# A change to a kernel

A Trainium2 kernel in raw Bass. Each change is traced through the code before it is run; then its result is given, and at the end why.

## The inputs

From the reference program:

~~~python
D_MODEL = 1024
BATCH = 1
SEQ = 256
DEPTH = 2
PLE_DIM = 256
N_EVEN = (DEPTH + 1) // 2
N_ODD = DEPTH // 2
D_FF = 2816
NORM_EPS = 1e-6
LN_EPS = 1e-5
GM_CHUNK = 128
GM_HEADS = 8
GM_HEAD_DIM = 128
GM_WIDTH = GM_HEADS * GM_HEAD_DIM
SSD_HEAD_DIM = 64
SSD_HEADS = 16
SSD_INNER = SSD_HEADS * SSD_HEAD_DIM
SSD_GROUPS = 2
SSD_STATE = 128
SSD_CONV = 4
SSD_CHUNK = 128
SSD_CONV_CH = SSD_INNER + 2 * SSD_GROUPS * SSD_STATE
HYB_IN = 2 * GM_WIDTH + SSD_INNER + SSD_CONV_CH + SSD_HEADS
HYB_OUT = GM_WIDTH + SSD_INNER
MLA_HEADS = 16
MLA_NOPE = 128
MLA_ROPE = 64
MLA_V = 128
MLA_Q_LORA = 256
MLA_KV_LORA = 128
MLA_QK = MLA_NOPE + MLA_ROPE
MLA_IN = MLA_Q_LORA + MLA_KV_LORA + MLA_ROPE
ROPE_BASE = 10000.0
ATTN_BLOCK = 128
kernel_name = "hybrid_gmlp_ssd_mla_macaron"
~~~

The reference program's inputs, by name, type and shape:

~~~text
x: float32 [1, 256, 1024]
p: float32 [2, 1, 256, 256]
positions: int32 [1, 256]
ffn1_pre_g: float32 [2, 1024]
ffn1_w_in: float32 [2, 1024, 5632]
ffn1_w_down: float32 [2, 2816, 1024]
ffn1_post_g: float32 [2, 1024]
mix_pre_g: float32 [2, 1024]
mix_post_g: float32 [2, 1024]
ffn2_pre_g: float32 [2, 1024]
ffn2_w_in: float32 [2, 1024, 5632]
ffn2_w_down: float32 [2, 2816, 1024]
ffn2_post_g: float32 [2, 1024]
ple_pre_g: float32 [2, 1024]
ple_w_gate: float32 [2, 1024, 1024]
ple_w_proj: float32 [2, 256, 1024]
ple_post_g: float32 [2, 1024]
hyb_w_in: float32 [1, 1024, 4624]
gm_ln_g: float32 [1, 1024]
gm_ln_b: float32 [1, 1024]
gm_w_s: float32 [1, 8, 128, 128]
gm_b_s: float32 [1, 8, 128]
ssd_conv_w: float32 [1, 4, 1536]
ssd_conv_b: float32 [1, 1536]
ssd_dt_bias: float32 [1, 16]
ssd_a_log: float32 [1, 16]
ssd_d: float32 [1, 16]
ssd_norm_g: float32 [1, 1024]
hyb_w_out: float32 [1, 2048, 1024]
mla_w_in: float32 [1, 1024, 448]
mla_q_norm_g: float32 [1, 256]
mla_kv_norm_g: float32 [1, 128]
mla_w_uq: float32 [1, 256, 3072]
mla_w_ukv: float32 [1, 128, 4096]
mla_w_out: float32 [1, 2048, 1024]
~~~

## The kernel

This version passes the check below. Parts that the changes do not touch are left out, as marked.

~~~python
from contextlib import ExitStack
import numpy as np
import concourse.bass as bass
from concourse import mybir
D = 1024
SEQ = 256
P = 128
D_FF = 2816
PLE = 256
BANK = 512
UNIT = 2048
RING = 3
KT = D // P
EPS = 1e-6
LN_EPS = 1e-5
CHUNK = 512
FULL = D_FF // CHUNK
FFN_UNITS = 33
GM_W = 1024
SSD_IN = 1024
CONV_CH = 1536
HEADS = 16
NOPE, ROPE, VD = 128, 64, 128
Q_LORA, KV_LORA = 256, 128
SCALE = float((NOPE + ROPE) ** -0.5)
ROPE_BASE = 10000.0
NEG = -1.0e30
STAGES = [("ffn", 0), ("hyb", 0), ("ffn", 1), ("ple", 0), ("ffn", 2), ("mla", 0), ("ffn", 3), ("ple", 1)]
N_UNITS = {"ffn": FFN_UNITS, "hyb": 26, "ple": 5, "mla": 15}
def hybrid_trunk(nc, stages, a, out):
    f32, f32r, bf16, i32 = mybir.dt.float32, mybir.dt.float32r, mybir.dt.bfloat16, mybir.dt.int32
    ALU = mybir.AluOpType
    ACT = mybir.ActivationFunctionType
    first = {}
    n_units = 0
    for s, (kind, _) in enumerate(stages):
        first[s] = n_units
        n_units += N_UNITS[kind]
    NS = len(stages)
    ctx = ExitStack()
    with ctx:
        base = 16512
        at = [base]
        def place(name, shape, dt=f32, offset=None):
            size = int(np.prod(shape[1:])) * (2 if dt == bf16 else 4)
            if offset is None:
                offset = at[0]
                at[0] += (size + 31) // 32 * 32
            return nc.alloc_sbuf_tensor_at(name, shape, dt, offset=offset)
        raw = place("raw", [P, RING, UNIT])
        WH = place("WH", [P, RING, UNIT], f32r)
        WL = place("WL", [P, RING, UNIT], f32r)
        x_at = at[0]
        XH = place("XH", [P, KT, SEQ], f32r)
        XL = place("XL", [P, KT, SEQ], f32r)
        c_at = at[0]
        CH = place("CH", [P, 16, SEQ], f32r)
        CL = place("CL", [P, 16, SEQ], f32r)
        h = place("h", [P, 2, D])
        PG = place("PG", [P, D])
        QG = place("QG", [P, D])
        hn_at = at[0]
        hn = place("hn", [P, 2, D])
        junk = place("junk", [P, 2, D])
        ident = place("ident", [P, P])
        zeros = place("zeros", [P, BANK], bf16)
        stat = place("stat", [P, 128])
        nhalf = place("nhalf", [P, 8])
        tri = place("tri", [P, P])
# ... lines 70 to 84 stand in the diff
        p_lo = place("p_lo", [P, 2, SEQ], f32r, offset=c_at + 8192 + 4096)
        PS = ctx.enter_context(nc.psum_tensor("PS", [P, 8, BANK], f32))
        A, B, C, T = 0, 1, 2, 3
        def acc(t):
            return PS[:, 4 + 2 * t:6 + 2 * t, :]
        sems = {}
        def sem(name):
            if name not in sems:
# ... lines 93 to 99 stand in the diff
        chains = {"dve_chain": 0, "pool_chain": 0}
        def link(eng, name, ins):
            chains[name] += 1
            ins.then_inc(sem(name), 1)
            eng.wait_ge(sem(name), chains[name])
        def unit_at(n, k, step):
            return n if k is None else k * step + n
        def load_unit(sp, n, k=None, step=0):
            if n >= RING:
                sp.wait_ge(sem("w_hi"), unit_at(n - RING + 1, k, step))
                sp.wait_ge(sem("w_lo"), unit_at(n - RING + 1, k, step))
            if k is None:
                src = a["stream"][n, :, :]
            else:
                src = a["stream"][bass.ds(k * step + n, 1), :, :].rearrange("a p n -> (a p) n")
            sp.dma_start(raw[:, n % RING, :], src).then_inc(sem(f"raw{n % RING}"), 16)
        def split_hi(act, n, k=None, step=0):
# ... lines 117 to 119 left out
            act.wait_ge(sem(f"raw{n % RING}"), rounds if k is None else k * (16 * step // RING) + rounds)
            if n >= RING:
                act.wait_ge(sem("w_used"), unit_at(n - RING + 1, k, step))
            act.activation(WH[:, n % RING, :], raw[:, n % RING, :], ACT.Copy).then_inc(sem("w_hi"), 1)
        def split_lo(dve, n, k=None, step=0):
            if n >= n_units:
                return
            dve.wait_ge(sem("w_hi"), unit_at(n + 1, k, step))
            dve.tensor_tensor(WL[:, n % RING, :], raw[:, n % RING, :], WH[:, n % RING, :],
                              ALU.subtract).then_inc(sem("w_lo"), 1)
        def splitter(eng, split):
            done = [0]
            def split_to(n):
                while done[0] <= n:
                    split(eng, done[0])
                    done[0] += 1
            return done, split_to
        def whole(tile, n):
            return tile[:, n % RING, :]
        def product(pe, out_ap, xh, xl, wh, wl, start, stop):
            pe.matmul(out_ap, xh, wh, start=start, stop=False)
            pe.matmul(out_ap, xl, wh, start=False, stop=False)
            return pe.matmul(out_ap, xh, wl, start=False, stop=stop)
        def tok(t):
            return slice(t * P, (t + 1) * P)
        def lagged(units):
            units = list(units)
            order = [(units[0], 0)]
# ... lines 148 to 154 stand in the diff
            for c in range(2):
                for q in range(2):
# ... lines 157 to 168 stand in the diff
        SQ, RS = 0, 1
        POST_RS, POST_SQ = 2, 3
        def post_factor(s):
# ... lines 172 to 198 stand in the diff
            h_ready(act, s, t)
            act.activation(junk[:, t, :], h[:, t, :], ACT.Square, scale=1.0 / 32, accum_out=col(s, t, SQ))\
               .then_inc(sem("pre_sq"), 1)
# ... lines 202 to 239 stand in the diff
            for a_ in range(2):
                pe.wait_ge(sem("hn_done"), 4 * s + 2 * t + a_ + 1)
                for q in range(4):
                    kt = 4 * a_ + q
                    ins = pe.transpose(PS[:, x_bank(s, t, a_), q * P:(q + 1) * P], hn[:, t, kt * P:(kt + 1) * P],
                                       ident[:, :])
                ins.then_inc(sem("x_tr"), 1)
        def x_there(pe, s, t, a_):
            pe.wait_ge(sem("x_lo"), 4 * s + 2 * t + a_ + 1)
        def x_half(tile, t, a_):
            return tile[:, 4 * a_:4 * a_ + 4, tok(t)]
        def x_psum(s, t, a_):
            return PS[:, x_bank(s, t, a_), :].rearrange("p (k n) -> p k n", n=P)
        def x_high(act, s, t):
            for a_ in range(2):
                act.wait_ge(sem("x_tr"), 4 * s + 2 * t + a_ + 1)
                act.activation(x_half(XH, t, a_), x_psum(s, t, a_), ACT.Copy).then_inc(sem("x_hi"), 1)
        def x_low(dve, s, t):
            for a_ in range(2):
                dve.wait_ge(sem("x_hi"), 4 * s + 2 * t + a_ + 1)
                dve.tensor_tensor(x_half(XL, t, a_), x_psum(s, t, a_), x_half(XH, t, a_), ALU.subtract)\
# ... lines 261 to 267 stand in the diff
                return
            split_to(m + 1)
            x_high(act, s, 0)
            if s:
                post_square(act, s - 1, 1)
            pre_square(act, s, 0)
# ... lines 274 to 304 stand in the diff
                pool.wait_ge(sem("pre_sq"), 2 * s + t + 1)
                inverse_rms(pool, s, t)
            if s:
                pool.wait_ge(sem("post_y"), 4 * s)
            pool.dma_start(PG[:, :], a["post_g"][s, :].partition_broadcast(P)).then_inc(sem("pg"), 16)
            if s + 1 < NS:
                pool.wait_ge(sem("hn_done"), 4 * s + 4)
                pool.dma_start(QG[:, :], a["pre_g"][s + 1, :].partition_broadcast(P)).then_inc(sem("qg"), 16)
        def ffn_chunk_pe(pe, f, s, g, c, k=None, half=False):
# ... lines 314 to 320 left out
            width = CHUNK // 2 if half else CHUNK
            units = 1 if half else 2
            per = KT // units
            pairs = [(j, t) for j in range(2 * units) for t in range(2)]
            for j, t in lagged(range(4)) if start else pairs:
                up, part = j // units, j % units
# ... lines 327 to 329 left out
                pe.wait_ge(sem("w_lo"), unit_at(n + 1, k, 6))
                wh = whole(WH, n).rearrange("p (k n) -> p k n", k=per)
                wl = whole(WL, n).rearrange("p (k n) -> p k n", k=per)
                if start and not up:
                    x_there(pe, s, t, part)
                if up and part == 0 and t == 0 and not start:
                    pe.wait_ge(sem("h_lo"), n1(1))
                if up and part == 0 and t == 1:
                    pe.wait_ge(sem("silu"), n2(0))
                bank = (C, A)[t] if up else (A, B)[t]
                for q in range(per):
                    kt = part * per + q
                    ins = product(pe, PS[:, bank, 0:width], XH[:, kt, tok(t)], XL[:, kt, tok(t)],
                                  wh[:, q, :], wl[:, q, :], kt == 0, kt == KT - 1)
                if t == 1:
                    ins.then_inc(sem("w_used"), 1)
# ... lines 346 to 354 stand in the diff
            for q in range(kts):
                for t in range(2):
                    ins = pe.transpose(PS[:, C + q // 2, (q % 2) * SEQ + t * P:(q % 2) * SEQ + (t + 1) * P],
                                       act_h[:, t, q * P:(q + 1) * P], ident[:, :])
            ins.then_inc(sem("h_tr"), 1)
        def ffn_pe(pe, s):
            f, u = stages[s][1], first[s]
# ... lines 362 to 365 left out
            with pe.Fori(0, FULL - 1) as k:
                n2, n1 = ffn_chunk_pe(pe, f, s, u + 4, 1, k)
                for j in range(2):
                    for t in range(2):
                        ffn_down_pe(pe, u + 8, j, t, k)
                ffn_transpose_pe(pe, n2)
            g = u + 4 + 6 * (FULL - 1)
            n2, n1 = ffn_chunk_pe(pe, f, s, g, FULL, half=True)
            ffn_down_pe(pe, g + 2, 0, 0)
            ffn_down_pe(pe, g + 2, 1, 0)
# ... lines 376 to 384 stand in the diff
            else:
                eng.wait_ge(sem("w_used"), unit_at(n + 1, k, 6))
        def ffn_silu(act, s, f, c, n, k=None, width=CHUNK):
            for t in range(2):
                v = 12 * f + 2 * c + t + 1
                ffn_product_done(act, "gate", f, c, t, n, k)
                if c == 0:
                    act.wait_ge(sem("pre_rs"), 2 * s + t + 1)
                if v > 2:
                    act.wait_ge(sem("acted"), v - 2 if k is None else k * 2 + (v - 2))
                act.activation(sg[:, t, 0:width], PS[:, (A, B)[t], 0:width], ACT.Silu, scale=col(s, t, RS))\
# ... lines 396 to 400 left out
        def ffn_high(act, f, c, k=None, kts=4, high=HH):
# ... lines 402 to 404 left out
        def ffn_low(dve, f, c, k=None, kts=4, high=HH, low=HL):
            v = 6 * f + c + 1
            dve.wait_ge(sem("h_hi"), v if k is None else k + v)
            dve.tensor_tensor(h_tile(low, kts), h_bank(kts), h_tile(high, kts), ALU.subtract)\
# ... lines 409 to 419 left out
        def ffn_act(act, s, done, split_to):
# ... lines 421 to 440 left out
            if s + 1 < NS and stages[s + 1][0] == "ple":
                act.wait_ge(sem("p_loaded"), 16 * (stages[s + 1][1] + 1))
                act.activation(p_hi[:, :, :], p_raw[:, :, :], ACT.Copy).then_inc(sem("p_hi"), 1)
            ffn_high(act, f, FULL, kts=2, high=TH)
            split_to(g + 5)
        def ffn_dve(dve, s, done, split_to):
            f, u = stages[s][1], first[s]
# ... lines 448 to 455 left out
            with dve.Fori(0, FULL - 1) as k:
                g = u + 4
                for j in range(2, 7):
                    split_lo(dve, g + j, k, 6)
                ffn_mult(dve, s, f, 1, g + 3, k)
                split_lo(dve, g + 7, k, 6)
                ffn_low(dve, f, 1, k)
            g = u + 4 + 6 * (FULL - 1)
            done[0] = g + 2
            split_to(g + 4)
            ffn_mult(dve, s, f, FULL, g + 1, width=CHUNK // 2)
            if s + 1 < NS and stages[s + 1][0] == "ple":
                dve.wait_ge(sem("p_hi"), stages[s + 1][1] + 1)
                dve.tensor_tensor(p_lo[:, :, :], p_raw[:, :, :], p_hi[:, :, :], ALU.subtract)\
                   .then_inc(sem("p_lo"), 1)
# ... lines 471 to 476 stand in the diff
                    .then_inc(sem("p_loaded"), 16)
        def ple_pe(pe, s):
            i, u = stages[s][1], first[s]
            pe.wait_ge(sem("p_lo"), i + 1)
# ... lines 481 to 519 stand in the diff
        P0, P1, P2, CT = 0, 4, 6, 2
        PAIR = [P0, P1, P2, P0, P2, P0, P1, P2, P0]
        NCH = CONV_CH // P
# ... lines 523 to 528 left out
        o = s_at
        cx = place("cx", [P, NCH, SEQ + 3], offset=o); o += NCH * (SEQ + 3) * 4 + 16
# ... lines 531 to 539 left out
        vt = hn
        gm_g = place("gm_g", [P, GM_W], offset=c_at)
        gm_b = place("gm_b", [P, GM_W], offset=c_at + 4096)
        dt_w = place("dt_w", [P, KT, HEADS], offset=c_at + 16384)
# ... lines 544 to 582 left out
        def hyb_pe(pe, s):
            u = first[s]
            def gemm(idx):
                gemm_free(pe, idx)
                order = lagged(range(2)) if idx == 0 else [(j, t) for j in range(2) for t in range(2)]
                for j, t in order:
# ... lines 589 to 593 left out
                    pe.wait_ge(sem("w_lo"), n + 1)
                    wh = whole(WH, n).rearrange("p (k n) -> p k n", k=4)
                    wl = whole(WL, n).rearrange("p (k n) -> p k n", k=4)
                    for q in range(4):
                        kt = 4 * j + q
                        ins = product(pe, PS[:, PAIR[idx] + t, :], XH[:, kt, tok(t)], XL[:, kt, tok(t)],
                                      wh[:, q, :], wl[:, q, :], kt == 0, kt == KT - 1)
                    if t == 1:
                        ins.then_inc(sem("w_used"), 1)
# ... lines 603 to 659 left out
            def transpose_out(src, t, done):
                for q in range(8):
                    ins = pe.transpose(PS[:, CT + q // 4, (q % 4) * P:(q % 4 + 1) * P],
                                       src[:, t, q * P:(q + 1) * P], ident[:, :])
                ins.then_inc(sem(done), 1)
            def out_unit(j, t):
                if j == 0 and t == 0:
# ... lines 667 to 673 stand in the diff
            gemm(2)
            transpose_conv_input(1)
            gemm(3)
# ... lines 677 to 679 left out
            for t in range(2):
                for kt in range(KT):
                    ins = product(pe, PS[:, P1, t * HEADS:(t + 1) * HEADS], XH[:, kt, tok(t)], XL[:, kt, tok(t)],
                                  dt_hi[:, kt, :], dt_lo[:, kt, :], kt == 0, kt == KT - 1)
# ... lines 684 to 745 left out
        def hyb_act(act, s, done, split_to):
            u = first[s]
            def evacuate(idx):
                act.wait_ge(sem("w_used"), u + 2 * idx + 2)
# ... lines 750 to 761 left out
                if idx == 0:
                    act.wait_ge(sem("pre_rs"), 2 * s + 2)
                for t in range(2):
                    ins = act.activation(dst[:, t, :], PS[:, PAIR[idx] + t, :], f, scale=col(s, t, RS))
                ins.then_inc(sem("hy_ev"), 1)
            def conv_silu(j):
                act.wait_ge(sem("hy_ca"), j + 1)
                act.activation(cx[:, 4 * j:4 * j + 4, 3:3 + SEQ], ca[:, :, :], ACT.Silu).then_inc(sem("hy_conv"), 1)
# ... lines 770 to 775 left out
            def out_high(t, base, tr, hi):
                act.wait_ge(sem(tr), t + 1)
                act.activation(CH[:, base:base + 8, tok(t)],
                               pair(CT).rearrange("p a (k n) -> p (a k) n", n=P), ACT.Copy).then_inc(sem(hi), 1)
            split_to(u + 2)
            act.wait_ge(sem("hy_dtw"), 16)
# ... lines 782 to 789 stand in the diff
            conv_silu(0)
            evacuate(2)
            split_to(u + 9)
# ... lines 793 to 837 left out
        def hyb_dve(dve, s, done, split_to):
# ... lines 839 to 841 left out
            def conv(j):
# ... lines 843 to 845 left out
                dve.tensor_copy(cx[:, 4 * j:4 * j + 4, 3:3 + SEQ], PS[:, CT:CT + 2, :]
                                .rearrange("p a (k n) -> p (a k) n", n=SEQ)).then_inc(sem("hy_cx"), 1)
                dve.wait_ge(sem("hy_cx"), j + 1)
                if j == 0:
                    dve.wait_ge(sem("hy_pad"), 1)
# ... lines 851 to 888 left out
            def normalise(c):
# ... lines 890 to 903 left out
                if c == 0:
                    dve.wait_ge(sem("hy_gm"), 32)
                chain(dve.tensor_tensor(vt[:, c, :], vt[:, c, :], gm_g[:, :], ALU.mult))
                dve.tensor_tensor(vt[:, c, :], vt[:, c, :], gm_b[:, :], ALU.add).then_inc(sem("hy_v"), 1)
# ... lines 908 to 916 left out
            def out_low(t, base, hi, lo):
                dve.wait_ge(sem(hi), t + 1)
                dve.tensor_tensor(CL[:, base:base + 8, tok(t)], pair(CT).rearrange("p a (k n) -> p (a k) n", n=P),
                                  CH[:, base:base + 8, tok(t)], ALU.subtract).then_inc(sem(lo), 1)
            def gated(t):
                dve.wait_ge(sem("hy_yd"), 2 * t + 2)
                dve.tensor_tensor(xs[:, t, :], flat_pair(P0), xs[:, t, :], ALU.add).then_inc(sem("hy_y"), 1)
# ... lines 924 to 931 left out
            dve.tensor_tensor(dt_lo[:, :, :], dt_w[:, :, :], dt_hi[:, :, :], ALU.subtract).then_inc(sem("hy_dtl"), 1)
# ... lines 933 to 938 left out
            dve.wait_ge(sem("pre_rs"), 2 * s + 2)
# ... lines 940 to 966 left out
            dve.tensor_tensor(DTE, ACS[:, 32:48], ACS[:, 0:HEADS], ALU.subtract).then_inc(sem("hy_dea"), 1)
# ... lines 968 to 1011 left out
                    ins = dve.scalar_tensor_tensor(y, y, GQ[:, 4 + 2 * t + g:5 + 2 * t + g], ng[:, g * BANK:(g + 1) * BANK],
                                                   ALU.mult, ALU.mult)
                ins.then_inc(sem("hy_yn"), 1)
# ... lines 1015 to 1031 stand in the diff
                                                            ALU.add))
                pool.tensor_tensor(RV, RV, nhalf[:, :], ALU.pow).then_inc(sem("hy_rv"), 1)
                if c == 0:
                    pool.wait_ge(sem("hy_v"), 1)
            pool.wait_ge(sem("w_used"), first[s] + 18)
            pool.dma_start(ng[:, :], a["ssd_g"].partition_broadcast(P)).then_inc(sem("hy_ng"), 16)
            pool.wait_ge(sem("hy_ysq"), 4)
            link(pool, "pool_chain", pool.tensor_scalar(GQ[:, 4:8], GQ[:, 0:4], 1.0 / 512, EPS, ALU.mult, ALU.add))
            pool.tensor_tensor(GQ[:, 4:8], GQ[:, 4:8], nhalf[:, 0:4], ALU.pow).then_inc(sem("hy_yrs"), 1)
        HALF = ROPE // 2
        kT = place("kT", [P, HEADS, SEQ], offset=x_at)
        o = s_at
        qT = place("qT", [P, HEADS, SEQ], offset=o); o += 16384
        vv = place("vv", [P, 2, HEADS * VD], offset=o); o += 16384
        qrT = place("qrT", [P, 8, SEQ], offset=o); o += 8192
        krT = place("krT", [P, SEQ], offset=o); o += 1024
# ... lines 1048 to 1051 left out
        qr = hn
        cn = place("cn", [P, 2, BANK], offset=c_at)
        cTH = place("cTH", [P, 3, SEQ], f32r, offset=c_at + 4096)
        cTL = place("cTL", [P, 3, SEQ], f32r, offset=c_at + 4096 + 3072)
# ... lines 1056 to 1060 left out
        LSQ, LRS = msm[:, 0:4], msm[:, 4:8]
# ... lines 1062 to 1076 left out
        def mla_pe(pe, s):
            u = first[s]
            for j, t in lagged(range(2)):
                if (j, t) == (0, 1):
                    transpose_x(pe, s, 1)
                pe.wait_ge(sem("w_lo"), u + j + 1)
# ... lines 1083 to 1085 left out
                for q in range(4):
                    kt = 4 * j + q
                    ins = product(pe, PS[:, t, 0:448], XH[:, kt, tok(t)], XL[:, kt, tok(t)],
                                  wh[:, q, 0:448], wl[:, q, 0:448], kt == 0, kt == KT - 1)
                if t == 1:
                    ins.then_inc(sem("w_used"), 1)
# ... lines 1092 to 1109 left out
            pe.wait_ge(sem("w_lo"), u + 3)
            for g in range(2):
# ... lines 1112 to 1114 left out
                ins.then_inc(sem("ml_X" if g == 0 else "w_used"), 1)
            pe.wait_ge(sem("w_lo"), u + 4)
# ... lines 1117 to 1125 left out
            ins.then_inc(sem("w_used"), 1)
            for g in range(2):
                pe.wait_ge(sem("w_lo"), u + 5 + g)
# ... lines 1129 to 1131 left out
                ins.then_inc(sem("w_used"), 1)
            pe.wait_ge(sem("w_lo"), u + 7)
            for t in range(2):
# ... lines 1135 to 1139 left out
                ins.then_inc(sem("w_used" if t else "ml_X"), 1)
# ... lines 1141 to 1147 left out
            def scores(hd):
# ... lines 1149 to 1151 left out
                for t in range(2):
                    n = (t + 1) * P
                    dst = PS[:, hd % 2, t * P:t * P + n]
                    pe.matmul(dst, qT[:, hd, tok(t)], kT[:, hd, 0:n], start=True, stop=False)
                    ins = pe.matmul(dst, qrT[lo:lo + 64, hd // 2, tok(t)], krT[lo:lo + 64, 0:n], start=False, stop=True)
# ... lines 1157 to 1164 left out
            def weighted_values(hd):
# ... lines 1166 to 1168 left out
                lo = (hd % 2) * SEQ
                w = slice(hd * VD, (hd + 1) * VD)
                pe.matmul(PS[:, T, lo:lo + SEQ], vv[:, 0, w], pT[:, hd % 2, 0:SEQ], start=True, stop=False)
                ins = pe.matmul(PS[:, T, lo + P:lo + SEQ], vv[:, 1, w], pT[:, hd % 2, SEQ:3 * P], start=False, stop=True)
# ... lines 1173 to 1179 stand in the diff
            scores(1)
            for j in range(8):
                transpose_probabilities(2 * j)
# ... lines 1183 to 1194 left out
        def group_ready(eng, s, n):
            u = first[s]
            if n == 0:
                eng.wait_ge(sem("ml_X"), 1)
            elif n == 5:
                eng.wait_ge(sem("ml_X"), 2)
            elif n == 7:
                eng.wait_ge(sem("ml_qrt"), 1)
            else:
                eng.wait_ge(sem("w_used"), u + {1: 3, 2: 4, 3: 5, 4: 6, 6: 7}[n])
        def group_part(n, part):
            b = group_bank(n) + 2 * part
            src = PS[:, b:b + 2, :]
# ... lines 1208 to 1216 left out
        def mla_act(act, s, done, split_to):
            u = first[s]
            split_to(u + 2)
            for t in range(2):
                if t == 0:
                    act.wait_ge(sem("ml_in"), 1)
                else:
                    act.wait_ge(sem("w_used"), u + 2)
                act.wait_ge(sem("pre_rs"), 2 * s + t + 1)
                act.activation(junk[:, t, 0:Q_LORA], PS[:, t, 0:Q_LORA], ACT.Square, scale=col(s, t, RS),
                               accum_out=LSQ[:, t:t + 1])
                act.activation(junk[:, t, Q_LORA:Q_LORA + KV_LORA], PS[:, t, Q_LORA:Q_LORA + KV_LORA], ACT.Square,
                               scale=col(s, t, RS), accum_out=LSQ[:, 2 + t:3 + t]).then_inc(sem("ml_sq"), 1)
# ... lines 1230 to 1235 left out
            def empty(n):
                group_ready(act, s, n)
                dst, src = group_part(n, 0)
                act.activation(dst, src, ACT.Copy).then_inc(sem("ml_XA"), 1)
# ... lines 1240 to 1251 left out
            def exponentials(hd):
                act.wait_ge(sem("ml_nm"), hd + 1)
                for t in range(2):
                    p = pr[:, hd % 2, t * P:t * P + (t + 1) * P]
                    c = 2 * hd + t
                    ins = act.activation(p, p, ACT.Exp, bias=NMX[:, c:c + 1], scale=SCALE, accum_out=SUM[:, c:c + 1])
# ... lines 1258 to 1265 left out
            for j in range(8):
# ... lines 1267 to 1270 left out
                if j < 7:
                    exponentials(2 * j + 3)
                act.wait_ge(sem("ml_O"), 2 * j + 2)
# ... lines 1274 to 1280 stand in the diff
            def rotate(x, y, t, n, tmp):
                c = cosT[:, t, :].unsqueeze(1).broadcast_to([P, n, HALF])
                sn = sinT[:, t, :].unsqueeze(1).broadcast_to([P, n, HALF])
# ... lines 1284 to 1288 left out
                dve.tensor_tensor(y[:, :, 0, :], w, x_, ALU.subtract)
                return dve.tensor_tensor(y[:, :, 1, :], y_, z_, ALU.add)
# ... lines 1291 to 1307 left out
            for t in range(2):
                dve.wait_ge(sem("ml_chi"), t + 1)
                dve.tensor_tensor(cTL[:, :, tok(t)], PS[:, C + t, 0:384].rearrange("p (k n) -> p k n", n=P),
                                  cTH[:, :, tok(t)], ALU.subtract).then_inc(sem("ml_clo"), 1)
                dve.tensor_copy(krT[:, tok(t)], PS[:, C + t, 384:512]).then_inc(sem("ml_krT"), 1)
            def empty(n):
                group_ready(dve, s, n)
                dst, src = group_part(n, 1)
                dve.tensor_copy(dst, src).then_inc(sem("ml_XD"), 1)
# ... lines 1317 to 1361 left out
            for j in range(8):
# ... lines 1363 to 1365 left out
                    normalise(2 * j + 2)
                    normalise(2 * j + 3)
                dve.wait_ge(sem("ml_Ohi"), j + 1)
# ... lines 1369 to 1379 stand in the diff
            link(pool, "pool_chain", pool.tensor_tensor(LRS, LRS, nhalf[:, 0:4], ALU.pow))
            for g in range(2):
                for t in range(2):
                    c = 2 * g + t
                    ins = pool.tensor_scalar(LRS[:, c:c + 1], LRS[:, c:c + 1], col(s, t, RS), None, ALU.mult)
            ins.then_inc(sem("ml_rs"), 1)
        r_at = s_at + 16384
# ... lines 1387 to 1400 left out
        def prelude_pool(pool):
# ... lines 1402 to 1404 left out
            pool.dma_start(inv[:, :], a["inv"].partition_broadcast(P)).then_inc(sem("rope_pos"), 16)
        def prelude_act(act):
# ... lines 1407 to 1410 left out
            act.activation(sh[:, :, :], ang[:, :, :], ACT.Sin, scale=0.5).then_inc(sem("rope_sin"), 1)
# ... lines 1412 to 1426 left out
        def prelude_dve_end(dve):
# ... lines 1428 to 1431 left out
            dve.tensor_scalar(cosT[:, :, :], sh[:, :, :], -2.0, 1.0, ALU.mult, ALU.add).then_inc(sem("rope_done"), 1)
        has_mla = any(kind == "mla" for kind, _ in stages)
        PES = {"ffn": ffn_pe, "ple": ple_pe, "hyb": hyb_pe, "mla": mla_pe}
        ACTS = {"ffn": ffn_act, "ple": ple_act, "hyb": hyb_act, "mla": mla_act}
        DVES = {"ffn": ffn_dve, "ple": ple_dve, "hyb": hyb_dve, "mla": mla_dve}
        POOL = {"ffn": ffn_pool, "ple": lambda pool, s: None, "hyb": hyb_pool, "mla": mla_pool}
        block = ctx.enter_context(nc.Block())
        @block.sync
        def _(sp):
            for t in range(2):
                sp.dma_start(h[:, t, :], a["x"][tok(t), :]).then_inc(sem(f"x_loaded{t}"), 16)
                load_unit(sp, t)
            for n in range(2, 2 * RING):
                load_unit(sp, n)
            rounds = (n_units - 2 * RING) // RING
            with sp.Fori(0, rounds) as k:
                for j in range(RING):
                    load_unit(sp, 2 * RING + j, k, RING)
# ... lines 1450 to 1458 stand in the diff
            pool.memset(ident[:, :], 0.0)
            pool.memset(tri[:, :], 1.0)
            pool.memset(cmask[:, :], 0.0)
# ... lines 1462 to 1470 left out
            for s, (kind, _) in enumerate(stages):
                boundary_pool(pool, s)
                POOL[kind](pool, s)
            boundary_pool(pool, NS)
        @block.scalar
        def _(act):
            done, split_to = splitter(act, split_hi)
            split_to(0)
            for s, (kind, _) in enumerate(stages):
                boundary_act(act, s, split_to)
                ACTS[kind](act, s, done, split_to)
            boundary_act(act, NS, split_to)
        @block.vector
        def _(dve):
# ... lines 1485 to 1493 stand in the diff
            for s, (kind, _) in enumerate(stages):
                transpose_x(pe, s, 0)
                PES[kind](pe, s)
# ... lines 1497 to 1500 left out
def ffn_units(w_in, w_down):
    gate, up = w_in[:, :D_FF], w_in[:, D_FF:]
    whole = FULL * CHUNK
# ... lines 1504 to 1509 left out
    for w in (gate, up):
        out.append(units_of(w[:, whole:], 8, CHUNK // 2))
# ... lines 1512 to 1587 left out
~~~

## The check

Each version is built for the chip and then run in the instruction-level simulator with its race detector on. The run must end, and the outputs must be finite and agree with the reference within bounds. A version can fail by a data race, a semaphore race, a deadlock, NaN or inf, wrong values, a read of memory that it has not written, or a refusal by the build. The simulator fills memory that was never written with NaN and refuses most reads of bytes that still belong to an earlier tile.

## Change 1, to the kernel above

~~~diff
--- before.py
+++ after.py
@@ -70,15 +70,15 @@
         cmask = place("cmask", [P, 2 * P])
         cosT = place("cosT", [P, 2, ROPE // 2])
         sinT = place("sinT", [P, 2, ROPE // 2])
-        small = place("small", [P, 256])
+        mark = place("mark", [P, 8])
         s_at = at[0]
         end = 229344
         sg = place("sg", [P, 2, CHUNK], offset=s_at)
         act_h = place("act_h", [P, 2, CHUNK], offset=s_at + 4096)
         HH = place("HH", [P, 4, SEQ], f32r, offset=c_at)
         HL = place("HL", [P, 4, SEQ], f32r, offset=c_at + 4096)
-        TH = place("TH", [P, 2, SEQ], f32r, offset=c_at + 16384)
-        TL = place("TL", [P, 2, SEQ], f32r, offset=c_at + 16384 + 2048)
+        TH = place("TH", [P, 2, SEQ], f32r, offset=s_at + 8192)
+        TL = place("TL", [P, 2, SEQ], f32r, offset=s_at + 8192 + 2048)
         gsb = place("gsb", [P, 2, D], offset=s_at + 8192)
         p_raw = place("p_raw", [P, 2, SEQ], offset=c_at + 8192)
         p_hi = place("p_hi", [P, 2, SEQ], f32r, offset=c_at + 8192 + 2048)
@@ -93,7 +93,7 @@
                 sems[name] = ctx.enter_context(nc.semaphore(name))
             return sems[name]
         for name in ("raw0", "raw1", "raw2", "w_hi", "w_lo", "w_used", "x_loaded0", "x_loaded1", "consts", "pg", "qg",
-                     "out_done", "ple_done", "post_sq", "post_y", "post_rs", "h_new", "pre_sq", "pre_rs", "hn_done",
+                     "out_done", "ple_done", "post_sq", "post_y", "post_rs", "w_lo_pool", "h_new", "pre_sq", "pre_rs", "hn_done",
                      "x_tr", "x_hi", "x_lo", "gate", "silu", "up", "acted", "h_tr", "h_hi", "h_lo",
                      "act_chain", "dve_chain", "pool_chain", "stored"):
             sem(name)
@@ -148,7 +148,7 @@
             for j in range(1, len(units)):
                 order += [(units[j], 0), (units[j - 1], 1)]
             return order + [(units[-1], 1)]
-        def wide(pe, n, t, bank, xh, xl, kt, start, stop, k=None, step=0):
+        def wide(pe, n, t, bank, xh, xl, kt, start, stop, done=None, k=None, step=0):
             pe.wait_ge(sem("w_lo"), unit_at(n + 1, k, step))
             wh = whole(WH, n).rearrange("p (k n) -> p k n", k=2)
             wl = whole(WL, n).rearrange("p (k n) -> p k n", k=2)
@@ -157,12 +157,10 @@
                     ins = product(pe, PS[:, bank + c, :], xh[:, kt + q, tok(t)], xl[:, kt + q, tok(t)],
                                   wh[:, q, c * BANK:(c + 1) * BANK], wl[:, q, c * BANK:(c + 1) * BANK],
                                   start and q == 0, stop and q == 1)
-            return ins
-        def projected(ins, t, last):
-            if t == 1:
-                ins.then_inc(sem("w_used"), 1)
-            elif last:
-                ins.then_inc(sem("out_done"), 1)
+                if (t, c) == (1, 1):
+                    ins.then_inc(sem("w_used"), 1)
+                elif done:
+                    ins.then_inc(sem(done), 1)
         def col(s, t, what):
             c = (2 * s + t) * 8 + what
             return stat[:, c:c + 1]
@@ -172,27 +170,25 @@
             return 0.5 if stages[s][0] == "ffn" else 1.0
         def half(a_):
             return slice(a_ * BANK, (a_ + 1) * BANK)
-        def source(s, t):
+        def source(s, t, b):
+            n = 2 * t + b
             if stages[s][0] == "ple":
-                return gsb[:, t, :], sem("ple_done"), 2 * sum(k == "ple" for k, _ in stages[:s]) + t + 1
-            if t:
-                return acc(t), sem("w_used"), first[s] + N_UNITS[stages[s][0]]
-            return acc(t), sem("out_done"), 1 + sum(k != "ple" for k, _ in stages[:s])
+                return gsb[:, t, half(b)], sem("ple_done"), 4 * sum(k == "ple" for k, _ in stages[:s]) + n + 1
+            if n == 3:
+                return PS[:, 7, :], sem("w_used"), first[s] + N_UNITS[stages[s][0]]
+            return PS[:, 4 + n, :], sem("out_done"), 3 * sum(k != "ple" for k, _ in stages[:s]) + n + 1
         def post_square(act, s, t):
-            src, ready, value = source(s, t)
-            act.wait_ge(ready, value)
-            for b in (1, 0):
+            for b in range(2):
                 if stages[s][0] == "ple":
-                    part = src[:, half(b)]
-                else:
-                    part = src[:, b, :]
-                    if b == 0:
-                        act.wait_ge(sem("post_y"), 4 * s + 2 * t + 1)
-                act.activation(junk[:, t, half(b)], part, ACT.Square, scale=1.0 / 32 / post_factor(s),
+                    ple_sigmoid(act, s, t, b)
+            for b in range(2):
+                src, ready, value = source(s, t, b)
+                act.wait_ge(ready, value)
+                act.activation(junk[:, t, half(b)], src, ACT.Square, scale=1.0 / 32 / post_factor(s),
                                accum_out=col(s, t, POST_SQ + b)).then_inc(sem("post_sq"), 1)
-        def h_ready(eng, s, t):
+        def h_ready(eng, s, t, b=1):
             if s:
-                eng.wait_ge(sem("h_new"), 2 * (s - 1) + t + 1)
+                eng.wait_ge(sem("h_new"), 4 * (s - 1) + 2 * t + b + 1)
             else:
                 eng.wait_ge(sem(f"x_loaded{t}"), 16)
         def pre_square(act, s, t):
@@ -202,38 +198,45 @@
         def inverse_rms(pool, s, t):
             link(pool, "pool_chain", pool.tensor_scalar(col(s, t, RS), col(s, t, SQ), 1.0, EPS, ALU.mult, ALU.add))
             pool.tensor_tensor(col(s, t, RS), col(s, t, RS), nhalf[:, 0:1], ALU.pow).then_inc(sem("pre_rs"), 1)
+        def gained(dve, s, t, b):
+            src, ready, value = source(s, t, b)
+            dve.wait_ge(ready, value)
+            dve.wait_ge(sem("post_sq"), 4 * s + 2 * t + b + 1)
+            if (t, b) == (0, 0):
+                dve.wait_ge(sem("pg"), 16 * (s + 1))
+            dve.tensor_tensor(hn[:, t, half(b)], src, PG[:, half(b)], ALU.mult).then_inc(sem("post_y"), 1)
         def post_inverse_rms(pool, s, t):
+            pool.wait_ge(sem("post_sq"), 4 * s + 2 * t + 2)
             link(pool, "pool_chain", pool.tensor_scalar(col(s, t, POST_RS), col(s, t, POST_SQ), col(s, t, POST_SQ + 1),
                                                         EPS / post_factor(s) ** 2, ALU.add, ALU.add))
             pool.tensor_tensor(col(s, t, POST_RS), col(s, t, POST_RS), nhalf[:, 0:1], ALU.pow)\
                 .then_inc(sem("post_rs"), 1)
-        def gained(dve, s, t):
-            if stages[s][0] == "ple" and t == 1:
-                ple_output(dve, s, 1)
-            src, ready, value = source(s, t)
-            dve.wait_ge(ready, value)
-            if t == 0:
-                dve.wait_ge(sem("pg"), 16 * (s + 1))
+        def update_h(dve, s, t, b):
+            dve.wait_ge(sem("post_y"), 4 * s + 2 * t + b + 1)
+            dve.scalar_tensor_tensor(h[:, t, half(b)], hn[:, t, half(b)], col(s, t, POST_RS), h[:, t, half(b)],
+                                     ALU.mult, ALU.add).then_inc(sem("h_new"), 1)
+        def behind(dve, s, t):
+            if s >= 0:
+                if stages[s][0] == "ple":
+                    ple_product(dve, s, t, 0)
+                    ple_product(dve, s, t, 1)
+                for b in range(2):
+                    gained(dve, s, t, b)
+                dve.wait_ge(sem("post_rs"), 2 * s + t + 1)
+                if t == 1 and s + 1 < NS:
+                    dve.wait_ge(sem("w_lo_pool"), s + 1)
+                    dve.memset(mark[:, :], 0.0).then_inc(sem("w_lo"), 1)
             for b in range(2):
-                if stages[s][0] == "ple":
-                    part = src[:, half(b)]
-                else:
-                    part = src[:, b, :]
-                    if b == 1:
-                        dve.wait_ge(sem("post_sq"), 4 * s + 2 * t + 1)
-                dve.tensor_tensor(hn[:, t, half(b)], part, PG[:, half(b)], ALU.mult).then_inc(sem("post_y"), 1)
-        def update_h(dve, s, t):
-            dve.wait_ge(sem("post_y"), 4 * s + 2 * t + 2)
-            dve.wait_ge(sem("post_rs"), 2 * s + t + 1)
-            dve.scalar_tensor_tensor(h[:, t, :], hn[:, t, :], col(s, t, POST_RS), h[:, t, :], ALU.mult, ALU.add)\
-               .then_inc(sem("h_new"), 1)
-        def normed(dve, s, t):
-            h_ready(dve, s, t)
-            if t == 0:
+                if s >= 0:
+                    update_h(dve, s, t, b)
+                if s + 1 < NS:
+                    normed(dve, s + 1, t, b)
+        def normed(dve, s, t, b):
+            h_ready(dve, s, t, b)
+            if (t, b) == (0, 0):
                 dve.wait_ge(sem("qg"), 16 * (s + 1))
-            for a_ in range(2):
-                dve.tensor_tensor(hn[:, t, half(a_)], h[:, t, half(a_)], QG[:, half(a_)], ALU.mult)\
-                   .then_inc(sem("hn_done"), 1)
+            dve.tensor_tensor(hn[:, t, half(b)], h[:, t, half(b)], QG[:, half(b)], ALU.mult)\
+               .then_inc(sem("hn_done"), 1)
         def x_bank(s, t, a_):
             return (2 * t if t == 0 or stages[s][0] != "ffn" else 4) + a_
         def transpose_x(pe, s, t):
@@ -261,7 +264,7 @@
                    .then_inc(sem("x_lo"), 1)
         def boundary_act(act, s, split_to):
             m = first[s] if s < NS else n_units
-            if s and stages[s - 1][0] != "ple":
+            if s:
                 post_square(act, s - 1, 0)
             if s == NS:
                 post_square(act, s - 1, 1)
@@ -274,31 +277,27 @@
             split_to(m + 2)
             x_high(act, s, 1)
             pre_square(act, s, 1)
-        def boundary_dve(dve, s, split_to):
+        def boundary_dve(dve, s, done, split_to):
             m = first[s] if s < NS else n_units
-            if s:
-                gained(dve, s - 1, 0)
-                update_h(dve, s - 1, 0)
+            behind(dve, s - 1, 0)
             if s == NS:
-                gained(dve, s - 1, 1)
-                update_h(dve, s - 1, 1)
+                behind(dve, s - 1, 1)
                 return
-            normed(dve, s, 0)
             x_low(dve, s, 0)
             if s:
-                gained(dve, s - 1, 1)
-                split_to(m + 1)
-                update_h(dve, s - 1, 1)
-            else:
-                split_to(m + 1)
-            normed(dve, s, 1)
+                done[0] = m + 2
+            behind(dve, s - 1, 1)
             split_to(m + 2)
             x_low(dve, s, 1)
         def boundary_pool(pool, s):
             if s:
-                for t in range(2):
-                    pool.wait_ge(sem("post_sq"), 4 * (s - 1) + 2 * t + 2)
-                    post_inverse_rms(pool, s - 1, t)
+                post_inverse_rms(pool, s - 1, 0)
+                if s < NS:
+                    n = first[s] + 1
+                    pool.wait_ge(sem("w_hi"), n + 1)
+                    pool.tensor_tensor(whole(WL, n), whole(raw, n), whole(WH, n), ALU.subtract)\
+                        .then_inc(sem("w_lo_pool"), 1)
+                post_inverse_rms(pool, s - 1, 1)
             if s == NS:
                 return
             for t in range(2):
@@ -346,9 +345,8 @@
                 elif part == units - 1:
                     ins.then_inc(sem("up" if up else "gate"), 1)
             return n2, n1
-        def ffn_down_pe(pe, g, j, t, k=None, last=False):
-            ins = wide(pe, g + j, t, 4 + 2 * t, HH, HL, 2 * j, False, last, k, 6)
-            projected(ins, t, last)
+        def ffn_down_pe(pe, g, j, t, k=None):
+            wide(pe, g + j, t, 4 + 2 * t, HH, HL, 2 * j, False, False, None, k, 6)
         def ffn_transpose_pe(pe, n2, kts=4):
             for t in range(2):
                 pe.wait_ge(sem("acted"), n2(t))
@@ -376,9 +374,9 @@
             ffn_transpose_pe(pe, n2, 2)
             ffn_down_pe(pe, g + 2, 0, 1)
             pe.wait_ge(sem("h_lo"), n1())
-            projected(wide(pe, g + 4, 0, 4, TH, TL, 0, False, True), 0, True)
+            wide(pe, g + 4, 0, 4, TH, TL, 0, False, True, "out_done")
             ffn_down_pe(pe, g + 2, 1, 1)
-            projected(wide(pe, g + 4, 1, 6, TH, TL, 0, False, True), 1, True)
+            wide(pe, g + 4, 1, 6, TH, TL, 0, False, True, "out_done")
         def ffn_product_done(eng, name, f, c, t, n, k):
             if t == 0:
                 eng.wait_ge(sem(name), unit_at(6 * f + c + 1, k, 1))
@@ -471,6 +469,11 @@
             ffn_low(dve, f, FULL, kts=2, high=TH, low=TL)
             split_to(g + 5)
         def ffn_pool(pool, s):
+            if s + 1 < NS and stages[s + 1][0] == "hyb":
+                hyb_early(pool)
+            if s + 1 < NS and stages[s + 1][0] == "mla":
+                h_ready(pool, s, 1)
+                mla_early(pool)
             if s + 1 < NS and stages[s + 1][0] == "ple":
                 h_ready(pool, s, 1)
                 pool.dma_start(p_raw[:, :, :], a["p_t"][stages[s + 1][1]].rearrange("(k p) n -> p k n", p=P))\
@@ -481,39 +484,30 @@
             for t in range(2):
                 pe.wait_ge(sem("post_sq"), 4 * (s - 1) + 2 * t + 2)
                 pe.wait_ge(sem("post_y"), 4 * (s - 1) + 2 * t + 2)
-                ins = wide(pe, u, t, 4 + 2 * t, p_hi, p_lo, 0, True, True)
-            ins.then_inc(sem("w_used"), 1)
+                wide(pe, u, t, 4 + 2 * t, p_hi, p_lo, 0, True, True)
             for j, t in lagged(range(4)):
                 if (j, t) == (0, 1):
                     transpose_x(pe, s, 1)
                 if j == 0:
                     x_there(pe, s, t, 1)
-                ins = wide(pe, u + 1 + j, t, 2 * t, XH, XL, 2 * j, j == 0, j == 3)
-                if t == 1:
-                    ins.then_inc(sem("w_used"), 1)
-                elif j == 3:
-                    ins.then_inc(sem("ple_gate"), 1)
+                wide(pe, u + 1 + j, t, 2 * t, XH, XL, 2 * j, j == 0, j == 3, "ple_gate" if j == 3 else None)
+        def ple_sigmoid(act, s, t, b):
+            i, n = stages[s][1], 2 * t + b
+            if n < 3:
+                act.wait_ge(sem("ple_gate"), 3 * i + n + 1)
+            else:
+                act.wait_ge(sem("w_used"), first[s] + 5)
+            act.wait_ge(sem("pre_rs"), 2 * s + t + 1)
+            act.activation(gsb[:, t, half(b)], PS[:, n, :], ACT.Sigmoid, scale=col(s, t, RS)).then_inc(sem("ple_sig"), 1)
+        def ple_product(dve, s, t, b):
+            n = 2 * t + b
+            dve.wait_ge(sem("ple_sig"), 4 * stages[s][1] + n + 1)
+            dve.tensor_tensor(gsb[:, t, half(b)], PS[:, 4 + n, :], gsb[:, t, half(b)], ALU.mult)\
+               .then_inc(sem("ple_done"), 1)
         def ple_act(act, s, done, split_to):
-            i, u = stages[s][1], first[s]
-            split_to(u + 5)
-            for t in range(2):
-                if t == 0:
-                    act.wait_ge(sem("ple_gate"), i + 1)
-                    act.wait_ge(sem("pre_rs"), 2 * s + 2)
-                else:
-                    post_square(act, s, 0)
-                    split_to(u + 6)
-                    act.wait_ge(sem("w_used"), u + 5)
-                act.activation(gsb[:, t, :].rearrange("p (a b) -> p a b", a=2), PS[:, 2 * t:2 * t + 2, :],
-                               ACT.Sigmoid, scale=col(s, t, RS)).then_inc(sem("ple_sig"), 1)
+            split_to(first[s] + 5)
         def ple_dve(dve, s, done, split_to):
-            i, u = stages[s][1], first[s]
-            split_to(u + 5)
-            ple_output(dve, s, 0)
-        def ple_output(dve, s, t):
-            dve.wait_ge(sem("ple_sig"), 2 * stages[s][1] + t + 1)
-            g = gsb[:, t, :].rearrange("p (a b) -> p a b", a=2)
-            dve.tensor_tensor(g, acc(t), g, ALU.mult).then_inc(sem("ple_done"), 1)
+            split_to(first[s] + 5)
         for name in ("p_loaded", "p_hi", "p_lo", "ple_gate", "ple_sig"):
             sem(name)
         XBC, Z, V, UU = (0, 1, 2), (3, 4), (5, 6), (7, 8)
@@ -667,7 +661,7 @@
                     pe.wait_ge(sem("hy_mixv"), 2)
                 if j == 4:
                     pe.wait_ge(sem("hy_ylo"), t + 1)
-                projected(wide(pe, u + 18 + j, t, 4 + 2 * t, CH, CL, 2 * j, j == 0, j == 7), t, j == 7)
+                wide(pe, u + 18 + j, t, 4 + 2 * t, CH, CL, 2 * j, j == 0, j == 7, "out_done" if j == 7 else None)
             gemm(0)
             gemm(1)
             transpose_conv_input(0)
@@ -782,8 +776,8 @@
             act.activation(dt_hi[:, :, :], dt_w[:, :, :], ACT.Copy).then_inc(sem("hy_dth"), 1)
             act.wait_ge(sem("hy_small"), 32)
             act.activation(NEGA, ALOG, ACT.Exp).then_inc(sem("hy_al"), 1)
+            split_to(u + 3)
             evacuate(0)
-            split_to(u + 4)
             split_to(u + 5)
             evacuate(1)
             split_to(u + 7)
@@ -1015,17 +1009,20 @@
             for t in range(2):
                 out_low(t, 8, "hy_yhi", "hy_ylo")
             split_to(u + 26)
-        def hyb_pool(pool, s):
-            pool.memset(cx[:, :, 0:3], 0.0).then_inc(sem("hy_pad"), 1)
+        def hyb_early(pool):
             pool.dma_start(dt_w[:, :, :], a["dt_w"]).then_inc(sem("hy_dtw"), 16)
             pool.dma_start(sm[:, 0:68], a["hy_cols"]).then_inc(sem("hy_small"), 16)
             pool.dma_start(sm[:, 68:116], a["hy_rows"].partition_broadcast(P)).then_inc(sem("hy_small"), 16)
             pool.dma_start(wsT[:, :, :], a["gm_w"]).then_inc(sem("hy_ws"), 16)
-            pool.dma_start(gm_g[:, :], a["gm_g"].partition_broadcast(P)).then_inc(sem("hy_gm"), 16)
-            pool.dma_start(gm_b[:, :], a["gm_b"].partition_broadcast(P)).then_inc(sem("hy_gm"), 16)
             pool.wait_ge(sem("hy_ws"), 16)
             pool.tensor_tensor(wsT[:, :, :], wsT[:, :, :], tri[:, :].unsqueeze(1).broadcast_to([P, 8, P]), ALU.mult)\
                 .then_inc(sem("hy_wsm"), 1)
+        def hyb_pool(pool, s):
+            if s == 0:
+                hyb_early(pool)
+            pool.memset(cx[:, :, 0:3], 0.0).then_inc(sem("hy_pad"), 1)
+            pool.dma_start(gm_g[:, :], a["gm_g"].partition_broadcast(P)).then_inc(sem("hy_gm"), 16)
+            pool.dma_start(gm_b[:, :], a["gm_b"].partition_broadcast(P)).then_inc(sem("hy_gm"), 16)
             for c in range(2):
                 pool.wait_ge(sem("hy_mv"), c + 1)
                 link(pool, "pool_chain", pool.tensor_scalar(RV, MV.rearrange("p (h q) -> p h q", q=2)[:, :, 1], LN_EPS, None,
@@ -1173,7 +1170,7 @@
                 ins.then_inc(sem("ml_O"), 1)
             def out_unit(j, t):
                 pe.wait_ge(sem("ml_Olo"), j + 1)
-                projected(wide(pe, u + 7 + j, t, 4 + 2 * t, CH, CL, 2 * j, j == 0, j == 7), t, j == 7)
+                wide(pe, u + 7 + j, t, 4 + 2 * t, CH, CL, 2 * j, j == 0, j == 7, "out_done" if j == 7 else None)
             pe.wait_ge(sem("ml_XA"), 7)
             pe.wait_ge(sem("ml_XD"), 7)
             scores(0)
@@ -1274,7 +1271,7 @@
                 act.activation(CH[:, 2 * j:2 * j + 2, :], PS[:, T, :].rearrange("p (k n) -> p k n", n=SEQ), ACT.Copy)\
                    .then_inc(sem("ml_Ohi"), 1)
                 if j:
-                    split_to(u + 9 + j)
+                    split_to(min(u + 9 + j, u + 15))
             split_to(u + 15)
         def mla_dve(dve, s, done, split_to):
             u = first[s]
@@ -1369,11 +1366,14 @@
                 dve.tensor_tensor(CL[:, 2 * j:2 * j + 2, :], PS[:, T, :].rearrange("p (k n) -> p k n", n=SEQ),
                                   CH[:, 2 * j:2 * j + 2, :], ALU.subtract).then_inc(sem("ml_Olo"), 1)
                 if j:
-                    split_to(u + 9 + j)
+                    split_to(min(u + 9 + j, u + 15))
             split_to(u + 15)
-        def mla_pool(pool, s):
+        def mla_early(pool):
             pool.dma_start(cg[:, 0:Q_LORA], a["q_g"].partition_broadcast(P)).then_inc(sem("ml_cg"), 16)
             pool.dma_start(cg[:, Q_LORA:Q_LORA + KV_LORA], a["kv_g"].partition_broadcast(P)).then_inc(sem("ml_cg"), 16)
+        def mla_pool(pool, s):
+            if s == 0:
+                mla_early(pool)
             pool.wait_ge(sem("ml_sq"), 2)
             pool.tensor_scalar(LRS[:, 0:2], LSQ[:, 0:2], 1.0 / Q_LORA, EPS, ALU.mult, ALU.add)
             link(pool, "pool_chain", pool.tensor_scalar(LRS[:, 2:4], LSQ[:, 2:4], 1.0 / KV_LORA, EPS, ALU.mult, ALU.add))
@@ -1450,9 +1450,10 @@
             for n in range((2 + rounds) * RING, n_units):
                 load_unit(sp, n)
             for t in range(2):
-                h_ready(sp, NS, t)
-                sp.dma_start(out[t * P:(t + 1) * P, :], h[:, t, :]).then_inc(sem("stored"), 16)
-            sp.wait_ge(sem("stored"), 32)
+                for b in range(2):
+                    h_ready(sp, NS, t, b)
+                    sp.dma_start(out[tok(t), half(b)], h[:, t, half(b)]).then_inc(sem("stored"), 16)
+            sp.wait_ge(sem("stored"), 64)
         @block.gpsimd
         def _(pool):
             pool.dma_start(QG[:, :], a["pre_g"][0, :].partition_broadcast(P)).then_inc(sem("qg"), 16)
@@ -1485,9 +1486,9 @@
             done, split_to = splitter(dve, split_lo)
             split_to(0)
             for s, (kind, _) in enumerate(stages):
-                boundary_dve(dve, s, split_to)
+                boundary_dve(dve, s, done, split_to)
                 DVES[kind](dve, s, done, split_to)
-            boundary_dve(dve, NS, split_to)
+            boundary_dve(dve, NS, done, split_to)
         @block.tensor
         def _(pe):
             pe.wait_ge(sem("consts"), 1)
~~~

### Trace

1. Hunks in order.
 - `small` becomes `mark` [P, 8]. TH/TL move from c_at+16384 to s_at+8192.
 - New semaphore `w_lo_pool`.
 - `wide` takes `done` and increments per bank; `projected` goes.
 - `source`, `post_square`, `h_ready` work per half. `gained`, `update_h`, `normed` likewise, joined in `behind`.
 - `boundary_act` squares half 0 for ple too. `boundary_dve` skips unit m+1; `boundary_pool` writes its WL.
 - ffn calls of `wide` follow the new signature. `ffn_pool` issues `hyb_early`/`mla_early`.
 - ple sigmoid and product go per bank, in the boundary.
 - hyb/mla `out_unit`, hyb `split_to`, the mla `min`, and the output stores (64) change.

2. Space. Before `mark`: 16512 + 73728 (raw, WH, WL) = 90240; XH/XL 106624; CH/CL 139392; h 147584; PG/QG 155776; hn 163968; junk 172160; ident, zeros, stat, nhalf, tri, cmask, cosT, sinT reach 176288. `mark` ends at 176320 where `small` ended at 177312. s_at falls by 992 bytes, so everything above moves down. No printed line still names `small`.

3. `wide`. Lines 155 and 156 nest c outside q, and the new `if (t, c) == (1, 1)` sits in the c loop. For t=0 with `done`: banks 4 and 5, two increments; t=1: bank 6 increments `done`, bank 7 increments `w_used`. That is three `out_done` per stage, matching `3 * ... + n + 1` for n=0..2, and n=3 waits `first[s] + N_UNITS`. For ffn, g = u+28, and the tail's t=1 calls mark units u+30, u+31, u+32 in that order: total u+33. ple: unit u marks at t=1, then u+1..u+4. `ffn_down_pe` passes `None, k, 6` into done, k, step. Counts agree.

4. Could two engines meet in one bank? The PSUM page of the Trainium skill makes any two engines in one bank and quadrant a collision. ACT squares bank 4 after out_done 1 while PE writes 5. DVE's `gained(0,0)` waits `post_sq` 4s+1, so ACT is then in bank 5 at most. `gained(0,1)` waits 4s+2. The same holds for 6 and 7. ple: ACT reads bank n after the gate's increment for that bank, PE is by then in n+1 or later; `ple_product` reads 4+n, which PE finished at unit u. Next, PE overwrites bank 0 in `transpose_x(s+1, 0)` only after `hn_done`, which follows `ple_product(t=0)` and so both t=0 sigmoids. Banks 2 and 3 (or 4 and 5 before ffn) wait for t=1's `hn_done`, behind all reads of these. Disjoint or ordered.

5. Does `w_lo` keep its meaning? At the end of each stage DVE has split unit m: ffn `split_to(g + 5)` = u+33, hyb u+26, ple `first[s] + 5`, mla now capped at u+15. So w_lo = m+1 and done = m+1. `done[0] = m + 2` skips m+1. Then `behind(dve, s - 1, 1)` waits `w_lo_pool` for s (Pool has incremented once per boundary 1..s) and the memset brings w_lo to m+2. `split_to(m + 2)` makes m+3. First trip: m=33, WL slot 34%3 = 1. Middle: mla with u = 130 gives m=145 (33+26+33+5+33=130), and j=7 would have asked for u+16 = 146, a double split; the `min` closes that. The last boundary, NS, takes neither branch. DVE alone increments w_lo, so no other increment can satisfy those waits.

6. Pool's split. It waits `w_hi` n+1 = m+2; ACT's split waited raw and `w_used` m-1, so the PE is finished with WL's slot and raw has landed. The raw slot is refilled only after w_lo m+2, which DVE raises after `w_lo_pool`. Operands are all SBUF, so GpSimd's bar on PSUM does not apply; the op and dtypes are those DVE uses. `mark` has no reader, and its successive writes are separated by many completed waits on DVE.

7. Deadlock? ACT: `post_square(s-1,0)`, split to m+1 (needs w_used m-1, PE's previous stage), `x_high(s,0)`, `post_square(s-1,1)`, `pre_square`. Pool: post_sq for t=0, w_hi m+2, then post_sq for t=1. DVE t=0 needs post_rs of t=0, which Pool issues before its split; ACT's split waits on nothing DVE has yet to do in this boundary. DVE t=1 then waits post_rs 2 and `w_lo_pool`, both free. PE at unit m+1, t=0 waits w_lo m+2, raised before update_h of t=1; its `transpose_x(s,1)` is later. For ple, PE reaches `(1,1)` giving w_used u+3, enough for ACT's unit u+5; `(3,0)` needs unit u+4, wanting u+2 from `(0,1)`. ACT's sigmoids wait ple_gate (the fourth `w_used` at `first[s] + 5`) and pre_rs, products follow, then squares wait `ple_done`. No cycle.

8. Per-half h. h_new rises 4 per stage in order (0,0),(0,1),(1,0),(1,1); `h_ready` with b=1 gives 4(s-1)+2t+2. `normed` b overwrites the hn half that `update_h` b read, after waiting its h_new. `pre_square` reads whole rows with b=1. `post_y` remains 4 per stage, so PG's reload at `4 * s` follows every `gained`. Stores: four of 16 make 64.

9. TH/TL at s_at+8192..12288: act_h ends at s_at+8192. gsb shares these bytes: its last reader, `gained`, precedes h_new, long before the ffn's last chunk; the next sigmoid follows PE's later ple_gate. cx covers s_at..+12432; its pad memset comes after `post_y` 4s, which required the final w_used. Ordered.

10. `hyb_early` runs in stage 0. dt_w at c_at+16384 is 512 bytes; HH/HL end at c_at+8192 and TH no longer lies there. sm and wsT are placed in left-out lines, as are the prelude's buffers at s_at+16384 and the calls that use them in stage 0. An overlap would be a race, but the printed lines show none. tri was written by Pool, which has since passed its `pool_chain` wait in `inverse_rms`, and the wait on `hy_ws` remains before the product that uses wsT. `mla_early` waits `h_ready(pool, s, 1)`, so the preceding ple is over; cg's address is left out too.

11. hyb ACT: `split_to(u + 3)` before `evacuate(0)` needs w_used u+1, from gemm(0)'s unit u, which needs only x and units already split. u+4 follows the evacuation. Ple's `split_to(first + 5)` is balanced on both engines.

12. Weighing. Counts, banks and order close everywhere printed. The riskiest new access is Pool's write of WL for unit m+1, closed by `dve.wait_ge(sem("w_lo_pool"), s + 1)` before the w_lo increment. The remaining doubt is where sm and wsT lie against the prelude's buffers. The version is expected to pass.

Verdict before the run: it passes the check (chance of passing: 77 in 100).

### Result

The version passed the check.

## Why change 1 passed

A near version failed with a semaphore race:

~~~text
SemaphoreRace: Pool (I-229) increments semaphore 104:w_lo from 34 to 35 and is not ordered after SP (I-182)'s wait for it >= 34, which can be met by DVE (I-523) (incremented it to 34) and also by this update: on hardware the wait may pass after either.
~~~

From that version to this one (the hunks that bear on the fault; 3 others are left out):

~~~diff
--- before.py
+++ after.py
@@ -71,5 +71,5 @@
         cosT = place("cosT", [P, 2, ROPE // 2])
         sinT = place("sinT", [P, 2, ROPE // 2])
-        small = place("small", [P, 256])
+        mark = place("mark", [P, 8])
         s_at = at[0]
         end = 229344
@@ -94,5 +94,5 @@
             return sems[name]
         for name in ("raw0", "raw1", "raw2", "w_hi", "w_lo", "w_used", "x_loaded0", "x_loaded1", "consts", "pg", "qg",
-                     "out_done", "ple_done", "post_sq", "post_y", "post_rs", "h_new", "pre_sq", "pre_rs", "hn_done",
+                     "out_done", "ple_done", "post_sq", "post_y", "post_rs", "w_lo_pool", "h_new", "pre_sq", "pre_rs", "hn_done",
                      "x_tr", "x_hi", "x_lo", "gate", "silu", "up", "acted", "h_tr", "h_hi", "h_lo",
                      "act_chain", "dve_chain", "pool_chain", "stored"):
@@ -224,4 +224,7 @@
                     gained(dve, s, t, b)
                 dve.wait_ge(sem("post_rs"), 2 * s + t + 1)
+                if t == 1 and s + 1 < NS:
+                    dve.wait_ge(sem("w_lo_pool"), s + 1)
+                    dve.memset(mark[:, :], 0.0).then_inc(sem("w_lo"), 1)
             for b in range(2):
                 if s >= 0:
@@ -285,6 +288,4 @@
                 done[0] = m + 2
             behind(dve, s - 1, 1)
-            if s:
-                dve.wait_ge(sem("w_lo"), m + 2)
             split_to(m + 2)
             x_low(dve, s, 1)
@@ -293,5 +294,8 @@
                 post_inverse_rms(pool, s - 1, 0)
                 if s < NS:
-                    split_lo(pool, first[s] + 1)
+                    n = first[s] + 1
+                    pool.wait_ge(sem("w_hi"), n + 1)
+                    pool.tensor_tensor(whole(WL, n), whole(raw, n), whole(WH, n), ALU.subtract)\
+                        .then_inc(sem("w_lo_pool"), 1)
                 post_inverse_rms(pool, s - 1, 1)
             if s == NS:
~~~

The risky place is the unit whose low half moves to Pool while every `w_lo` wait still counts units in order. Here Pool signals only `w_lo_pool`. DVE runs `dve.wait_ge(sem("w_lo_pool"), s + 1)` and then raises `w_lo` itself on `dve.memset(mark[:, :], 0.0)`. One engine makes all the increments, in unit order, so a value names one set of finished units.

The near version called `split_lo(pool, first[s] + 1)`, which increments `w_lo` from Pool after waiting only for `w_hi`. At the boundary after a first stage of kind ffn, m is 33 and Pool's unit is 34. SP's refill with unit 36 waits for `w_lo` at 34, meaning unit 33 is done. Nothing orders Pool's increment after that wait or after DVE's own, so Pool's could supply the 34 while unit 33 is still being split. The message names these three: DVE I-523, Pool I-229 and SP I-182's wait. The later `dve.wait_ge(sem("w_lo"), m + 2)` in `boundary_dve` made DVE wait for both increments but ordered nothing for SP.

The rule, that no unordered second increment may meet a wait in place of the one it counts, comes from the message. The simulator's pass covers only the simulated run; no run on a chip is shown.

The trace in hindsight. The forecast was right. Step 5 decided it: "DVE alone increments w_lo, so no other increment can satisfy those waits", with step 6 closing the raw slot's refill at m+2. Recounts agree: 992 bytes, m = 33 and 145, ffn units u+30 to u+32, three `out_done` per stage other than ple, 64 on `stored`. Step 10 rested on left-out lines for sm, wsT, cg and the prelude's buffers. The pass settles, for the simulator, that these early loads neither race nor spoil values.

To carry over. When part of a counted sequence moves to another engine, check that each wait on the count can be met only by the intended increments; a separate semaphore, with the original engine raising the shared count after waiting on it, keeps that so.
